# A change to a kernel

A Trainium2 kernel in raw Bass. Each change is traced through the code before it is run; then its result is given, and at the end why.

## The inputs

From the reference program:

~~~python
D_MODEL = 1024
BATCH = 1
SEQ = 256
DEPTH = 1
N_MEM = 256
EPS = 1e-6
HEAD_DIM = 64
DIL_PATTERNS = ((128, 1), (512, 4), (2048, 16))
N_GROUPS = len(DIL_PATTERNS)
ATTN_SLOTS = 4
ATTN_HEADS = N_GROUPS * ATTN_SLOTS
ATTN_WIDTH = ATTN_HEADS * HEAD_DIM
ATTN_OUT = ATTN_SLOTS * HEAD_DIM
ROT_DIM = HEAD_DIM // 4
ROPE_THETA = 500000.0
CONV_WIDTH = 768
CONV_K = 3
MEM_HEADS = 4
MEM_HEAD_DIM = 128
MEM_WIDTH = MEM_HEADS * MEM_HEAD_DIM
N_BRANCH = 3
IN_SIZES = (ATTN_WIDTH, ATTN_WIDTH, ATTN_WIDTH, CONV_WIDTH, CONV_WIDTH, CONV_WIDTH,
            MEM_WIDTH, N_BRANCH * D_MODEL)
IN_COLS = sum(IN_SIZES)
IN_SPLITS = tuple(int(c) for c in np.cumsum(IN_SIZES)[:-1])
N_EXPERT_GROUPS = 4
EXPERTS_PER_GROUP = 8
N_EXPERTS = N_EXPERT_GROUPS * EXPERTS_PER_GROUP
TOP_K = 2
EXPERT_FF = 512
MOE_BLOCK = 256
GRID_W = 64
CTX_LEN = 256
D_MIX = 2 * D_MODEL
SSD_WIDTH = D_MIX // 2
SSD_HEAD_DIM = 64
SSD_HEADS = SSD_WIDTH // SSD_HEAD_DIM
SSD_GROUPS = 2
SSD_STATE = 128
def setup_inputs(seed=0):
    out = dict(first_inputs(seed))
    for name, value in second_inputs(seed + 1).items():
        if name != "x":
            out[name + "_2"] = value
    return out
def setup_inputs(seed=0):
    import zlib
    import numpy as np
    out = dict(_drawn_inputs(seed))
    spreads = {}
    factors = {'g_mem': 8.0,
     'g_qn_attn': 6.019,
     'g_kn_attn': 4.198,
     'g_qn_mem': 8.0,
     'g_kn_mem': 4.044,
     'b_router_group': 23.408,
     'b_router_expert': 27.01,
     'ctx_2': 3.821,
     'c_ctx_2': 3.101,
     'b_ada_2': 3.05,
     'conv_b_ssd_2': 64.0,
     'd_skip_ssd_2': 64.0,
     'norm_w_ssd_2': 12.024,
     'norm_w_gdn_2': 2.727,
     'ln2_b_2': 2.856,
     'g_ffn': 3.724}
    for name, (base, spread) in spreads.items():
        noise = np.random.default_rng([zlib.crc32(name.encode()), seed]).standard_normal(out[name].shape)
        drawn = base * np.exp(spread * noise) if base else spread * noise
        out[name] = __import__('jax').numpy.asarray(drawn.astype(out[name].dtype))
    for name, factor in factors.items():
        out[name] = (out[name] * factor).astype(out[name].dtype)
    return out
~~~

## The kernel

This version passes the check below. Parts that the changes do not touch are left out, as marked.

~~~python
from contextlib import ExitStack
import concourse.bass as bass
import numpy as np
from concourse import mybir
F32 = mybir.dt.float32
I32 = mybir.dt.int32
ALU = mybir.AluOpType
ACT = mybir.ActivationFunctionType
AX = mybir.AxisListType
P = 128
D = 1024
KD = D // P
SEQ = 256
# ... lines 14 to 19 stand in the diff
EPS = 1e-6
LN_EPS = 1e-5
FAR = -1e30
# ... lines 23 to 25 left out
ROT = DH // 8
# ... lines 27 to 30 left out
CAP = 32
# ... lines 32 to 40 left out
SSD_HEADS, SSD_P, SSD_G, SSD_N = 16, 64, 2, 128
GDN_HEADS, GDN_DH = 8, 128
# ... lines 43 to 61 left out
        assert key not in self.at, key
# ... lines 63 to 72 left out
def expert_phases():
    phases = [("start", 0.0)]
    for e in range(EXPERTS):
# ... lines 76 to 79 left out
        if e % 4 == 1 and e // 4 + 1 < QUADS:
            phases.append((f"gather {e // 4 + 1}", 3.7))
        if e % 4 == 1 and e // 4:
# ... lines 83 to 99 stand in the diff
        if n == 1:
            phases.append(("decays", 1.0))
        if n == 3:
# ... lines 103 to 105 left out
    first = {"rows": 4.0, "gram": 4.0, "rep": 4.0, "kS": 10.0}
    return phases + [(f"{phase} {m}", first.get(phase, delta[phase]) if m == 0 else delta[phase])
                     for phase, m in delta_phases(range(4))]
def mixed_schedule():
    experts, context = expert_phases(), context_phases()
    total = sum(cost for _, cost in context)
    order, given, taken = [], 0.0, 0
    for i, (phase, _) in enumerate(experts):
# ... lines 114 to 122 left out
    before = ["in0", "in1", "in2", "in3", "in4", "in9", "mk0", "mk1"]
# ... lines 124 to 126 left out
    for stream, phase in schedule:
# ... lines 128 to 137 left out
    after = ["xb0", "xb1", "xb2", "k0", "k1", "v0", "v1", "q0", "q1", "gt0", "gt1", "z0", "z1"]
# ... lines 139 to 142 left out
def two_block_kernel(nc, a, out):
    before_experts, mixed_names, after_experts = weight_stream(SCHEDULE)
    ctx = ExitStack()
    with ctx:
# ... lines 147 to 154 left out
        ident, ones, upto, since, below, above, blk16, off_below, off_above, slot_row = (const[:, i, :] for i in range(10))
# ... lines 156 to 170 left out
        area = sb("area", [P, AREA])
# ... lines 172 to 199 left out
        S = at(28684, 3, 2, SEQ)
# ... lines 201 to 275 left out
        y_root = small(1, 768, NT, SSD_G)
# ... lines 277 to 287 left out
        qT = at(20096, GDN_HEADS, SEQ)
        y_ssd = at(12288, NT, D)
# ... lines 290 to 298 left out
        y_tmp = at(29568, 512)
        gate_silu = at(30080, NT, D)
        z_silu = at(32128, NT, D)
        ssd_gain = at(14336, D)
        def delta_buffers(wide, keys, triangle, MT_at, M2_at, U_at, T_at, K_at, QK_at, small_at):
            return {"spread": at(wide, 16, GDN_HEADS, 16), "rep": at(wide, 16, GDN_HEADS, 16), "XT": at(wide, GDN_HEADS, P),
                    "kT": at(keys, GDN_HEADS, P), "A": at(triangle, GDN_HEADS, P), "MT": at(MT_at, GDN_HEADS, P),
                    "M2T": at(M2_at, GDN_HEADS, P), "U": at(U_at, GDN_HEADS, P), "T": at(T_at, GDN_HEADS, P),
                    "M": at(K_at, GDN_HEADS, P), "k_rest": at(K_at, GDN_HEADS, P), "QK": [at(place, GDN_HEADS, P) for place in QK_at],
# ... lines 308 to 314 stand in the diff
        o_square = at(33152, D)
        yoT = at(8192, 2 * KD, SEQ)
        mod_rows = at(4096, 4, D)
# ... lines 318 to 324 left out
        order = TileOrder()
# ... lines 326 to 328 left out
        def wait_filled(eng, key):
            n, bank, _ = order.at[key]
            eng.wait_ge(filled, n + 1)
            return psum[:, bank, :]
        def drain_of(key):
            return drained[order.at[key][1]]
        def wait_drained(eng, key):
            _, bank, turn = order.at[key]
            eng.wait_ge(drained[bank], turn + 1)
        s = {name: sem(name) for name in (
# ... lines 339 to 345 left out
            "rest_gate_in", "rest_up_in", "rest_down_in", "rest_h2_turned", "rest_h2_ready", "dta_in", "xdt_ready",
            "x_ready", "x_scaled", "c_cleared", "c_cols_ready", "part_filled", "part_ready", "parts_ready",
            "out_done", "mod_in", "hctx_ready", "hlat_ready", "pads_ready", "conv_ready", "channels_ready", "abs_ready",
# ... lines 349 to 355 stand in the diff
            kind, i = name.rstrip("0123456789"), int(name[len(name.rstrip("0123456789")):] or 0)
            if name.startswith("w2"):
# ... lines 358 to 422 left out
        STEPS = ((0, 0, 0), (1, 0, 1), (0, 1, 1), (1, 1, 0), (0, 2, 2), (1, 2, 3), (0, 3, 3), (1, 3, 2))
        LATENT = range(4, 8)
        CHANNELS = ([(kind, i) for kind, n in (("xs", 8), ("bm", 2), ("k", 8), ("v", 8)) for i in range(n)],
# ... lines 426 to 432 stand in the diff
            if side and kind in ("bm", "cm", "q"):
                return {"bm": bmT, "cm": cmT, "q": qT}[kind][:, i, :]
# ... lines 435 to 477 left out
                nc.tensor.matmul(open_tile(("state", m, g)), bm[side][:, t, g * P:(g + 1) * P],
                                 x_rest[side][m % 2 if side == 0 else 0][:, g * 512:(g + 1) * 512],
                                 start=True, stop=True).then_inc(filled, 1)
        def gdn_pe(pe, steps, open_tile, transposes):
            for phase, m in delta_phases(steps):
                d, ci, c = STEPS[m]
                side, t = c // NT, c % NT
                tok, b, state = slice(t * P, (t + 1) * P), delta[side], gdn_state[d]
                def eight(key, h, lhs, rhs):
                    dst = open_tile((key, m, h))
                    for i in range(4):
                        last = nc.tensor.matmul(dst[:, i * P:(i + 1) * P], lhs(4 * h + i), rhs(4 * h + i), start=True, stop=True)
                    last.then_inc(filled, 1)
                def of(name):
                    return lambda head: b[name][:, head, :]
                if phase == "rows":
                    pe.wait_ge(s["kn_ready"], c + 1)
                    for h in range(2):
                        transposes(("gkT", m, h), [k_gdn[side][:, t, head * P:(head + 1) * P] for head in range(4 * h, 4 * h + 4)])
                    for h in range(2):
                        transposes(("gR", m, h), [cum[side][:, d, t, 16 + head:17 + head].to_broadcast([P, P])
                                                  for head in range(4 * h, 4 * h + 4)])
                if phase == "gram":
# ... lines 501 to 506 stand in the diff
                    pe.wait_ge(s["spread_ready"], m + 1)
                    columns = b["spread"].rearrange("p i h j -> p (i h j)")
                    for q in range(4):
                        nc.tensor.matmul(open_tile(("gRep", m, q)), blk16, columns[:, 512 * q:512 * q + 512],
                                         start=True, stop=True).then_inc(filled, 1)
                if phase == "kS" and ci:
                    for h in range(2):
                        wait_drained(pe, ("gS", m - 2, h))
                        eight("gK", h, of("kT"), lambda head: state[:, head, :])
                if phase == "M":
                    pe.wait_ge(s["XT_ready"], m + 1)
                    for h in range(2):
                        pe.wait_ge(s["off_ready"], 2 * m + h + 1)
                        eight("gM", h, of("XT"), of("A"))
                        eight("gMT", h, of("A"), of("XT"))
                if phase == "u":
                    for h in range(2):
                        if ci:
                            pe.wait_ge(s["r_ready"], 2 * (m - 2) + h + 1)
                            eight("gu", h, of("XT"), of("T"))
                        else:
                            pe.wait_ge(s["kv_ready"], 2 * m + h + 1)
                            eight("gu", h, of("XT"), of("U"))
                if phase == "M2":
                    for h in range(2):
                        wait_drained(pe, ("gM", m, h))
                        wait_drained(pe, ("gMT", m, h))
                        eight("gM2", h, of("M"), of("MT"))
                if phase == "t":
                    for h in range(2):
                        wait_drained(pe, ("gM2", m, h))
                        wait_drained(pe, ("gu", m, h))
                        eight("gT", h, of("M2T"), of("U"))
                if phase == "w":
# ... lines 541 to 552 stand in the diff
                        eight("gv", h, of("MT"), of("U"))
                if phase == "out":
                    for h in range(2):
                        wait_drained(pe, ("gv", m, h))
                        if side:
                            wait_drained(pe, ("gQK", m, h))
                            eight("go2", h, lambda head: b["QK"][m % 2][:, head, :], of("U"))
                        if ci < 3:
                            pe.wait_ge(s["k_rest_ready"], 2 * m + h + 1)
# ... lines 562 to 586 left out
        def second_block_pe(pe, open_tile, unit, used, transposes, product, tokens_by_weights, split_product):
# ... lines 588 to 604 left out
            def gate_tiles(steps_of):
                for kind, i, t in steps_of:
                    if t == 0:
                        gate_tiles.w, = unit(f"{kind}{i}")
# ... lines 609 to 614 stand in the diff
                    wait_drained(pe, ("turned", 1, n))
            for i, m in enumerate(LATENT):
                d, ci, c = STEPS[m]
                tok = slice((c - 2) * P, (c - 1) * P)
                dst = open_tile(("cb", m))
                for g in range(SSD_G):
                    last = nc.tensor.matmul(dst[:, g * P:(g + 1) * P], bmT[:, g, tok], cmT[:, g, tok], start=True, stop=True)
                last.then_inc(filled, 1)
                for q in range(4):
                    dst = open_tile(("ssd_rows", m, q))
                    for j in range(4):
                        last = nc.tensor.transpose(dst[:, j * P:(j + 1) * P],
                                                   cum[1][:, d, c - 2, 4 * q + j:4 * q + j + 1].to_broadcast([P, P]), ident)
                    last.then_inc(filled, 1)
                for g in range(SSD_G):
                    wait_drained(pe, ("state", m - 2, g))
# ... lines 631 to 637 stand in the diff
                    dst = open_tile(("y_inner", m, g))
                    for j in range(8):
                        h = 8 * g + j
# ... lines 641 to 651 left out
            def mod_sum(tile):
                pe.wait_ge(s["part_ready"], tile - MOD_FIRST + 1)
                if tile > MOD_FIRST:
                    pe.wait_ge(s["mod_drained"], tile - MOD_FIRST)
                nc.tensor.matmul(psum[:, 7, :], ad_pick[:, 0:1].to_broadcast([P, P]), ad_part, start=True, stop=True)\
                  .then_inc(s["mod_filled"], 1)
            def q_sums(t):
                pe.wait_ge(s["q_square_ready"], t + 1)
                dst = open_tile(("q_sums", t))
                for h in range(GDN_HEADS):
                    last = nc.tensor.matmul(dst[:, h:h + 1], q_square[:, h, :], ones[:, 0:1], start=True, stop=True)
# ... lines 663 to 669 stand in the diff
                        mod_sum(tile - 1)
                    if tile < 12:
                        mod_part(tile)
                if phase in ("M2 4", "M2 5"):
                    q_sums(int(phase[-1]) - 4)
            pe.wait_ge(s["y_ready"], NT * SSD_G)
            for src, rows in enumerate((y_ssd, o_gdn)):
                for t in ((0, 1), (1, 0))[src]:
                    if src:
                        pe.wait_ge(s["o_normed"], 2 - t)
# ... lines 680 to 705 left out
            for t in range(NT):
                pe.wait_ge(s["h_ffn_ready"], t + 1)
# ... lines 708 to 742 left out
        def cumulate_act(eng, side):
            eng.wait_ge(s["cum_ready"], side + 1)
            for rows in (cum_exp, total, rest):
                src = cum if rows is cum_exp else rows
                nc.scalar.activation(rows[side], src[side], ACT.Exp).then_inc(s["cum_exp"], 1)
# ... lines 748 to 774 left out
        def key_squares_act(eng, side):
# ... lines 776 to 778 left out
            for t in range(NT):
                for h in range(GDN_HEADS):
                    nc.scalar.activation(k_junk[side][:, t, h, :], k_gdn[side][:, t, h * P:(h + 1) * P],
                                         ACT.Square, accum_out=k_root[side][:, t, h:h + 1]).then_inc(s["k_sums"], 1)
        def gdn_act(eng, steps):
            for phase, m in delta_phases(steps):
# ... lines 785 to 810 left out
                if phase == "kS" and ci:
                    for h in range(2):
# ... lines 813 to 815 left out
                        for i in range(4):
                            head = 4 * h + i
                            ins = nc.scalar.activation(b["T"][:, head, :], src[:, i * P:(i + 1) * P], ACT.Copy,
                                                       scale=beta_cum[side][:, d, t, head:head + 1])
                        ins.then_inc(drain_of(("gK", m, h)), 1)
# ... lines 821 to 854 left out
        def second_block_act(eng, root, copy_out):
            columns_act(1, copy_out)
            decay_columns_act(eng, 1)
            for n in range(len(CHANNELS[1]) + 1):
# ... lines 859 to 861 left out
                    activate_act(eng, 1, n - 1)
                if n == 3:
                    decays_act(eng, 1)
# ... lines 865 to 874 stand in the diff
                if i == 0:
                    root(k_root[1])
            def part_out(tile):
                eng.wait_ge(s["part_filled"], tile - MOD_FIRST + 1)
# ... lines 879 to 885 stand in the diff
                    root(y_root)
                if phase == "u 6":
# ... lines 888 to 904 left out
        def decays_dve(eng, side, step, link):
# ... lines 906 to 910 left out
            v.tensor_tensor(raw[side][:, :, 32:48], src[:, :, 48:64],
                            gate_bias[:, 32:48].unsqueeze(1).to_broadcast([P, NT, 16]), ALU.add).then_inc(drain_of(("dta", side)), 1)
# ... lines 913 to 927 left out
        def cumulate_dve(eng, side, step):
# ... lines 929 to 933 left out
            v.tensor_tensor(rest[side], total[side], cum[side], ALU.subtract).then_inc(s["cum_ready"], 1)
        def beta_cum_dve(eng, side):
            eng.wait_ge(s["beta_ready"], side + 1)
            eng.wait_ge(s["cum_exp"], 3 * side + 3)
            for d in range(2):
                nc.vector.tensor_tensor(beta_cum[side][:, d, :, :], beta[side][:, :, 8 * d:8 * d + 8],
                                        cum_exp[side][:, d, :, 16:24], ALU.mult).then_inc(s["beta_cum_ready"], 1)
# ... lines 941 to 967 left out
        def ssd_state_dve(eng, m, link, spread):
            v = nc.vector
            d, ci, c = STEPS[m]
            side, t, state = c // NT, c % NT, ssd_state[STEPS[m][0]]
            for g in range(SSD_G):
                key = ("state", m, g)
                if ci:
# ... lines 975 to 977 left out
                    v.tensor_tensor(state[:, g, :], src, state[:, g, :], ALU.add).then_inc(drain_of(key), 1)
                else:
                    v.tensor_copy(state[:, g, :], wait_filled(eng, key)).then_inc(drain_of(key), 1)
        gdn_heads = lambda ap: ap.rearrange("p (h d) -> p h d", d=GDN_DH)
        def gdn_dve(eng, steps, link, spread):
            v = nc.vector
            for phase, m in delta_phases(steps):
# ... lines 985 to 990 left out
                if phase == "rows":
                    for which, clip in (("A", ALU.max), ("QK", ALU.min))[:1 + side]:
                        dst = b["A"] if which == "A" else b["QK"][m % 2]
                        for h, heads in halves:
                            src = four("gR", h)
                            for i in range(4):
                                ins = v.tensor_scalar(dst[:, 4 * h + i, :], src[:, i, :],
                                                      cum[side][:, d, t, 16 + 4 * h + i:17 + 4 * h + i], 0.0, ALU.subtract, clip)
                            if which == "A" and side:
                                ins.then_inc(s["gdn_clipped"], 1)
                            else:
                                ins.then_inc(drain_of(("gR", m, h)), 1)
                if phase == "gram":
                    for h, heads in halves:
                        eng.wait_ge(s["gdn_decay"], 2 * m + h + 1)
                        src = four("gKK", h)
                        for i in range(4):
                            head = 4 * h + i
                            ins = v.scalar_tensor_tensor(b["A"][:, head, :], src[:, i, :], beta[side][:, t, 8 * d + head:8 * d + head + 1],
                                                         b["A"][:, head, :], ALU.mult, ALU.mult)
                        ins.then_inc(drain_of(("gKK", m, h)), 1)
                    for h, heads in halves:
                        wait_drained(eng, ("gKK", m, h))
                    for q in range(4):
                        part = slice(32 * q, 32 * q + 32)
                        ins = v.tensor_copy(b["pairs"][part, :, :], b["A"][part, :, part])
                    link(ins)
                    link(v.tensor_scalar(b["rows"], b["pairs"][:, :, 0:16], odd_16[:, 0:1], None, ALU.mult))
                    link(v.scalar_tensor_tensor(b["rows"], b["pairs"][:, :, 16:32], odd_16[:, 1:2], b["rows"], ALU.mult, ALU.add))
                    if m not in (0, 4):
                        wait_filled(eng, ("gu", m - 1, 1))
# ... lines 1022 to 1031 stand in the diff
                        eng.wait_ge(s["kv_ready"], 2 * m + h + 1)
                        v.tensor_tensor(b["T"][:, heads, :], b["U"][:, heads, :], b["T"][:, heads, :], ALU.subtract).then_inc(s["r_ready"], 1)
# ... lines 1034 to 1040 stand in the diff
                if phase == "out":
                    for h, heads in halves:
                        if side:
                            dst = gdn_heads(o_gdn[:, t, 512 * h:512 * h + 512])
                            wait_drained(eng, ("go1", m, h))
# ... lines 1046 to 1048 left out
                        if ci < 3:
                            state, src = gdn_state[d][:, heads, :], four("gS", h)
                            if ci == 0:
                                v.tensor_copy(state, src).then_inc(drain_of(("gS", m, h)), 1)
                            else:
                                link(v.tensor_tensor(state, state, spread(total[side][:, d, t, 16 + 4 * h:20 + 4 * h], 4, P), ALU.mult))
                                v.tensor_tensor(state, src, state, ALU.add).then_inc(drain_of(("gS", m, h)), 1)
                yield f"{phase} {m}"
        def context_dve(eng, step, link, root_ask, root_take, spread):
# ... lines 1058 to 1074 left out
            for m in range(4):
# ... lines 1076 to 1080 left out
                if m == 0:
                    eng.wait_ge(s["k_sums"], NT * GDN_HEADS)
# ... lines 1083 to 1091 left out
        def second_block_dve(eng, step, link, root_mean, root_ask, root_take, square_sums, spread):
# ... lines 1093 to 1110 left out
                if is_turned(1, n):
                    wait_drained(eng, ("turned", 1, n))
# ... lines 1113 to 1118 stand in the diff
                if i == 0:
                    eng.wait_ge(s["k_sums"], 2 * NT * GDN_HEADS)
                    root_ask(k_root[1], 1.0)
                if i == 1:
                    root_take(k_root[1], "k_rooted")
                if i:
                    wait_filled(eng, ("y_inner", m - 1, 1))
                ins = v.tensor_tensor(ssd_heads(xdt), ssd_heads(xs[1][:, t, :]),
                                      spread(soft[1][:, t, 16 * d:16 * d + 16], SSD_HEADS, SSD_P), ALU.mult)
                ins.then_inc(s["xdt_ready"], 1)
                if ci < 3:
                    if i:
                        wait_filled(eng, ("state", m - 1, 1))
# ... lines 1132 to 1136 left out
                src = wait_filled(eng, key)[:, 0:2 * P].rearrange("p (g c) -> p g c", g=SSD_G)
                v.tensor_tensor(cb_mask, src, order_of, ALU.mult).then_inc(drain_of(key), 1)
                for q in range(4):
                    key = ("ssd_rows", m, q)
                    src = wait_filled(eng, key)
                    for j in range(4):
                        ins = v.tensor_scalar(att[:, q, j, :], src[:, j * P:(j + 1) * P],
                                              cum[1][:, d, t, 4 * q + j:4 * q + j + 1], 0.0, ALU.subtract, ALU.min)
                    ins.then_inc(drain_of(key), 1)
                for g in range(SSD_G):
# ... lines 1147 to 1151 left out
                    part = y_ssd[:, t, g * 512:(g + 1) * 512]
                    link(v.tensor_tensor(part, part, y_tmp, ALU.add))
                wait_drained(eng, ("cb", m))
                for q in range(4):
                    n += 1
                    eng.wait_ge(s["ssd_decay"], n)
# ... lines 1158 to 1163 stand in the diff
                    v.tensor_tensor(part, wait_filled(eng, key), part, ALU.add).then_inc(drain_of(key), 1)
                    wait_drained(eng, key)
                if ci < 3:
                    ssd_state_dve(eng, m, link, spread)
            def modulate(i):
                if i == MOD_FIRST:
                    eng.wait_ge(s["rows2_in"], 16)
                eng.wait_ge(s["mod_filled"], i - MOD_FIRST + 1)
# ... lines 1172 to 1185 stand in the diff
                v.scalar_tensor_tensor(y_ssd[:, t, part], y_ssd[:, t, part], y_root[:, t, g:g + 1],
                                       ssd_gain[:, part], ALU.mult, ALU.mult).then_inc(s["y_ready"], 1)
            def q_squares(t):
                v.tensor_tensor(q_square, qT[:, :, t * P:(t + 1) * P], qT[:, :, t * P:(t + 1) * P], ALU.mult)\
# ... lines 1190 to 1193 left out
            def o_squares(t):
                rows, junk = gdn_heads(o_gdn[:, t, :]), gdn_heads(o_square)
                link(v.tensor_tensor(junk, rows, rows, ALU.mult))
                link(v.tensor_reduce(o_root[:, t, :], junk, AX.X, ALU.add))
# ... lines 1198 to 1208 stand in the diff
                if phase == "M 5":
                    root_take(y_root)
                    q_squares(1)
                if phase == "M 6":
                    for t in range(NT):
                        wait_drained(eng, ("q_sums", t))
                    root_ask(q_root, 1.0)
                if phase == "M 7":
# ... lines 1217 to 1224 left out
            eng.wait_ge(s["gate_gain"], NT)
# ... lines 1226 to 1229 left out
            for t in (1, 0):
                if t == 0:
                    root_take(o_root[:, 0, :])
                rows = gdn_heads(o_gdn[:, t, :])
                link(v.tensor_tensor(o_root[:, t, :], o_root[:, t, :], q_root[:, t, :], ALU.mult))
                link(v.tensor_tensor(rows, rows, spread(o_root[:, t, :], 8, GDN_DH), ALU.mult))
                v.tensor_tensor(o_gdn[:, t, :], o_gdn[:, t, :], gate_silu[:, t, :], ALU.mult).then_inc(s["o_normed"], 1)
            def residual(key, t, half, gate):
                part, tmp = slice(half * WIDE, (half + 1) * WIDE), ffn_tmp[:, half, :]
                v.tensor_tensor(tmp, wait_filled(eng, (key, t, half)), mod_rows[:, gate, part], ALU.mult)\
# ... lines 1240 to 1244 left out
            def layer_norm(ss, gain, then):
# ... lines 1246 to 1252 left out
                for t in range(NT):
                    if t == 0:
                        eng.wait_ge(s["norm_in"], 16 * 4)
                    link(v.scalar_tensor_tensor(x[:, t, :], x[:, t, :], ss[:, t:t + 1], norm_rows[:, gain, :], ALU.mult, ALU.mult))
                    then(t, v.tensor_tensor(x[:, t, :], x[:, t, :], norm_rows[:, gain + 1, :], ALU.add))
            def modulated(t, ins):
                link(ins)
                link(v.tensor_tensor(h_ffn[:, t, :], x[:, t, :], mod_rows[:, 2, :], ALU.mult))
                v.tensor_tensor(h_ffn[:, t, :], h_ffn[:, t, :], mod_rows[:, 1, :], ALU.add).then_inc(s["h_ffn_ready"], 1)
            eng.wait_ge(s["mod_drained"], 12 - MOD_FIRST)
# ... lines 1263 to 1276 left out
            layer_norm(stats[:, 8:10], 2, lambda t, ins: ins.then_inc(s["x_ready"], 1))
        def normed_keys_pool(eng, g, side):
            eng.wait_ge(s["k_rooted"], side + 1)
# ... lines 1280 to 1287 left out
            eng.wait_ge(s["beta_cum_ready"], 2 * side + 2)
        def gdn_pool(eng, g, steps, link):
            for phase, m in delta_phases(steps):
                d, ci, c = STEPS[m]
                side, t = c // NT, c % NT
                b = delta[side]
                halves = [(h, slice(4 * h, 4 * h + 4), slice(512 * h, 512 * h + 512)) for h in range(2)]
                by_head = lambda ap: ap.unsqueeze(2).to_broadcast([P, 4, P])
                by_row = lambda ap: ap.unsqueeze(1).to_broadcast([P, 4, P])
                if phase == "rows" and side:
                    for h, heads, dims in halves:
                        part = b["QK"][m % 2][:, heads, :]
                        eng.wait_ge(s["gdn_decayT"], 2 * (m - 4) + h + 1)
# ... lines 1301 to 1306 stand in the diff
                            wait_filled(eng, ("gS", m - 1, h))
                        g.tensor_tensor(b["U"][:, heads, :], gdn_heads(v_gdn[side][:, t, dims]),
                                        by_head(beta[side][:, t, 8 * d + 4 * h:8 * d + 4 * h + 4]), ALU.mult).then_inc(s["kv_ready"], 1)
                if phase == "M2" and ci < 3:
                    for h, heads, dims in halves:
                        wait_filled(eng, ("gM2", m, h))
                        g.tensor_tensor(b["k_rest"][:, heads, :], gdn_heads(k_gdn[side][:, t, dims]),
                                        by_head(rest[side][:, d, t, 16 + 4 * h:20 + 4 * h]), ALU.mult).then_inc(s["k_rest_ready"], 1)
                if phase == "rep":
                    eng.wait_ge(s["spread_ready"], m + 1)
                    for h, heads, dims in halves:
                        part = b["A"][:, heads, :]
                        g.tensor_tensor(part, part, by_row((off_below, off_above)[d]), ALU.mult).then_inc(s["off_ready"], 1)
                    rep, Y, tmp = b["rep"], b["Y"], b["step"]
                    link(g.tensor_copy(Y, unit_16.unsqueeze(2).to_broadcast([P, 16, GDN_HEADS])))
                    for q in range(4):
                        wait_drained(eng, ("gRep", m, q))
                    for j in (range(15), range(15, 0, -1))[d]:
# ... lines 1325 to 1336 stand in the diff
                yield f"channel{n}"
                if n == 1:
                    yield "decays"
# ... lines 1340 to 1351 left out
        def second_block_pool(eng, g, link):
# ... lines 1353 to 1359 left out
            g.memset(pad[0], 0.0).then_inc(s["pads_ready"], 1)
            interleave(experts_pool(), context_pool(eng, g, link))
            eng.wait_ge(s["hlat_ready"], NT)
# ... lines 1363 to 1373 stand in the diff
                        wait_drained(eng, ("gt", i, t))
                    g.tensor_tensor(gdn_heads(gate_silu[:, t, :]), gdn_heads(gate_silu[:, t, :]),
                                    gdn_gain[:, :].unsqueeze(1).to_broadcast([P, GDN_HEADS, GDN_DH]), ALU.mult)\
                     .then_inc(s["gate_gain"], 1)
            for h in range(2):
                wait_filled(eng, ("go2", 7, h))
            eng.wait_ge(s["kv_ready"], 16)
            for i, name in enumerate(("ln1_g_2", "ln1_b_2", "ln2_g_2", "ln2_b_2")):
                eng.dma_start(norm_rows[:, i, :], a[name][0].partition_broadcast(P)).then_inc(s["norm_in"], 16)
            eng.wait_ge(s["h_ffn_ready"], NT)
# ... lines 1384 to 1408 left out
        def rest_pe(pe):
            for bank in range(8):
                pe.wait_ge(drained[bank], order.used[bank])
# ... lines 1412 to 1423 left out
            with pe.Fori(0, EXPERTS) as i:
                for t in range(NT):
                    rows = slice(t * P, (t + 1) * P)
# ... lines 1427 to 1476 left out
        def experts_pe(pe, open_tile, unit, used, transposes):
# ... lines 1478 to 1486 left out
            def wide(e, part):
                q, rows = e // 4, slice(CAP * (e % 4), CAP * (e % 4) + CAP)
# ... lines 1489 to 1572 left out
        def experts_act(eng, copy_out):
            def y_out(e):
                q, rows = e // 4, slice(CAP * (e % 4), CAP * (e % 4) + CAP)
# ... lines 1576 to 1608 left out
        def experts_dve(eng):
            v = nc.vector
            def y_out(e):
                q, rows = e // 4, slice(CAP * (e % 4), CAP * (e % 4) + CAP)
# ... lines 1613 to 1617 left out
                v.tensor_copy(y_quad[rows, q % 2, 3 * 256:4 * 256], src[3 * CAP:4 * CAP, 0:256]).then_inc(drain_of(("y", e)), 1)
# ... lines 1619 to 1652 left out
        def _(pe):
# ... lines 1654 to 1666 left out
            def transposes(key, sources, banks=None):
                t = open_tile(key, banks)
                for j, src in enumerate(sources):
                    rows, width = src.shape
# ... lines 1671 to 1755 left out
            def scores(j):
# ... lines 1757 to 1766 left out
                for i in range(2):
                    if kind < 3:
                        head = 4 * kind + pair + 2 * i
# ... lines 1770 to 1778 left out
            def values(j):
# ... lines 1780 to 1790 left out
                for i in range(2):
                    head = (4 * kind if kind < 3 else 0) + pair + 2 * i
# ... lines 1793 to 2001 left out
        def _(eng):
            steps, roots = [0], [0]
            v = nc.vector
            def step(ins):
                steps[0] += 1
                ins.then_inc(s["dve_step"], 1)
            def link(ins):
                step(ins)
                eng.wait_ge(s["dve_step"], steps[0])
            def root_ask(ss, n, eps=EPS):
                roots[0] += 1
                v.tensor_scalar(ss, ss, 1.0 / n, eps, ALU.mult, ALU.add).then_inc(s["root_asked"], 1)
            def root_take(ss, signal=None):
                eng.wait_ge(s["root_done"], roots[0])
                ins = v.reciprocal(ss, ss)
                if signal:
                    ins.then_inc(s[signal], 1)
# ... lines 2019 to 2023 left out
            def square_sums(src, junk, ss):
                link(v.tensor_tensor_reduce(junk, src, src, 1.0, 0.0, ALU.mult, ALU.add, ss))
            def spread(ap, *shape):
# ... lines 2027 to 2066 left out
            eng.wait_ge(s["dve_step"], steps[0])
# ... lines 2068 to 2081 left out
            for t in range(NT):
# ... lines 2083 to 2094 left out
                eng.wait_ge(s["dve_step"], steps[0])
                x1, x2 = heads[:, :, 0:ROT], heads[:, :, ROT:2 * ROT]
                tmp = squares[:, :, 0:4 * ROT].rearrange("p h (f r) -> p f h r", f=4)
# ... lines 2098 to 2101 left out
                eng.wait_ge(s["dve_step"], steps[0])
                step(v.tensor_tensor(x1, tmp[:, 0, :, :], tmp[:, 1, :, :], ALU.subtract))
                eng.wait_ge(s["dve_step"], steps[0])
                v.tensor_tensor(x2, tmp[:, 2, :, :], tmp[:, 3, :, :], ALU.add).then_inc(s["qk_ready"], 1)
            for t in range(NT):
# ... lines 2107 to 2117 left out
                eng.wait_ge(s["dve_step"], steps[0])
                v.tensor_tensor(heads[:, 4:8, :], heads[:, 4:8, :],
                                mem_gain[:, 1, :].unsqueeze(1).to_broadcast([P, 4, MEM_DH]), ALU.mult).then_inc(s["qk_ready"], 1)
            def logits(j):
# ... lines 2122 to 2126 left out
                if kind < 3:
                    rows = mask[:, t if kind == 0 else kind + 1, :]
# ... lines 2129 to 2135 left out
            def outputs(j):
# ... lines 2137 to 2142 left out
                else:
# ... lines 2144 to 2147 left out
                    v.tensor_tensor(o_mem[:, t, :].rearrange("p (h d) -> p h d", h=4)[:, pair:pair + 3:2, :], src,
                                    spread(rden, 2, MEM_DH), ALU.mult).then_inc(drain_of(key), 1)
# ... lines 2150 to 2174 left out
            for t in range(NT):
# ... lines 2176 to 2178 left out
                eng.wait_ge(s["dve_step"], steps[0])
                v.tensor_tensor(e, low.unsqueeze(1).to_broadcast([P, 3, 4]), m, ALU.subtract).then_inc(s["peaks_ready"], 1)
# ... lines 2181 to 2190 left out
                eng.wait_ge(s["dve_step"], steps[0])
# ... lines 2192 to 2194 left out
            for branch in (1, 0, 2):
                for t in range(NT):
                    for half in range(2):
# ... lines 2198 to 2204 left out
                        else:
# ... lines 2206 to 2208 left out
                            if branch == 2:
                                eng.wait_ge(s["dve_step"], steps[0])
# ... lines 2211 to 2241 left out
            v.tensor_tensor(r_log, src[:, 0:72].rearrange("p (t c) -> p t c", t=NT),
                            router_b[:, :].unsqueeze(1).to_broadcast([P, NT, 36]), ALU.add).then_inc(drain_of("router"), 1)
# ... lines 2244 to 2246 left out
            v.tensor_tensor(r_tmp[:, 0, :, 0:4], groups, spread(peak, NT, 4), ALU.subtract).then_inc(s["gate_logits"], 1)
            def first_of(values, top, out, n, signal=None):
# ... lines 2249 to 2252 left out
                ins = v.tensor_tensor(out, out, spread(r_col[:, 1, :], NT, n), ALU.is_equal)
                if signal:
                    ins.then_inc(s[signal], 1)
# ... lines 2256 to 2264 left out
            eng.wait_ge(s["dve_step"], steps[0])
# ... lines 2266 to 2309 left out
        def _(eng):
            g, steps = nc.gpsimd, [0]
            def link(ins):
                steps[0] += 1
                ins.then_inc(s["pool_step"], 1)
                eng.wait_ge(s["pool_step"], steps[0])
# ... lines 2316 to 2353 left out
        def _(sp):
            def load(name):
                for dst, (src, tiles) in zip(unit_views(name), unit_source(name)):
                    rows = src if len(src.shape) == 3 else src.rearrange("(k p) n -> p k n", p=P)
# ... lines 2358 to 2398 left out
~~~

## The check

Each version is built for the chip and then run in the instruction-level simulator with its race detector on. The run must end, and the outputs must be finite and agree with the reference within bounds. A version can fail by a data race, a semaphore race, a deadlock, NaN or inf, wrong values, a read of memory that it has not written, or a refusal by the build. The simulator fills memory that was never written with NaN and refuses most reads of bytes that still belong to an earlier tile.

## Change 1, to the kernel above

~~~diff
--- before.py
+++ after.py
@@ -14,6 +14,7 @@
 NT = SEQ // P
 MAIN, FIVE, THREE = (0, 1, 2, 3, 4, 5), (0, 1, 2, 3, 4), (5, 6, 7)
 CTX_GAP = 3
+STATE_FREE = ("rows", "gram", "rep", "cross", "expand")
 SLOTS = 6
 SLOT = 2048
 WIDE = 512
@@ -83,17 +84,17 @@
             phases.append((f"scatter {e // 4 - 1}", 3.5))
     return phases + [("end", 5.0)]
 def delta_phases(steps):
-    order = [(phase, steps[0]) for phase in ("rows", "gram", "rep")]
+    order = [(phase, steps[0]) for phase in STATE_FREE]
     for m in steps:
-        for phase in ("kS", "M", "rows", "u", "M2", "gram", "t", "w", "rep", "x", "v", "out"):
-            if phase not in ("rows", "gram", "rep"):
+        for phase in ("kS", "M", "rows", "u", "M2", "gram", "t", "w", "rep", "x", "v", "cross", "out", "expand"):
+            if phase not in STATE_FREE:
                 order.append((phase, m))
             elif m + 1 in steps:
                 order.append((phase, m + 1))
     return order
 def context_phases():
     delta = {"rows": 2.4, "gram": 2.0, "rep": 3.6, "kS": 1.9, "M": 3.8, "u": 1.9, "M2": 1.9, "t": 1.9, "w": 1.9, "x": 1.9,
-             "v": 1.9, "out": 1.9}
+             "v": 1.9, "out": 1.9, "cross": 0.0, "expand": 0.0}
     phases = []
     for n in range(28):
         phases.append((f"channel{n}", 4.0 if CTX_GAP <= n < 26 else 0.5))
@@ -308,7 +309,7 @@
                     "rows": at(small_at, GDN_HEADS, 16), "Y": at(small_at + 128, 16, GDN_HEADS), "step": at(small_at + 256, 16, GDN_HEADS),
                     "pairs": at(small_at + 384, GDN_HEADS, 32)}
         delta = [delta_buffers(26592, 28640, 29664, 30688, 31712, 20096, 32736, 21120, (), 33760),
-                 delta_buffers(8192, 16000, 17024, 10240, 11264, 26240, 27264, 28288, (25216, 32128), 15360)]
+                 delta_buffers(8192, 16000, 17024, 10240, 11264, 25216, 27264, 28288, (26240, 32128), 15360)]
         unit_16, odd_16 = stats[:, 24:40], stats[:, 40:42]
         o_tmp = [at(27264 + 512 * h, 4, P) for h in range(2)]
         q_square = at(33152, GDN_HEADS, P)
@@ -349,7 +350,7 @@
             "abs_exp", "one_ready", "one_ln", "beta_raw", "beta_ready", "rate_ready", "log_a_ready", "cum_ready", "cum_exp",
             "x_rest_ready", "ssd_decay", "att_ready", "kn_ready", "q_square_ready",
             "gdn_clipped", "gdn_decay", "gdn_decayT", "gdn_masked", "gdn_maskedT", "n_ready",
-            "one_plus_n", "off_ready", "spread_ready", "XT_ready", "r_ready", "kv_ready", "k_rest_ready", "k_sums", "gate_gain", "k_rooted", "y_ready", "o_normed", "mod_filled", "mod_drained", "rows2_in", "norm_in", "h_ffn_ready", "beta_cum_ready",
+            "one_plus_n", "off_ready", "spread_ready", "XT_ready", "Y_ready", "r_ready", "kv_ready", "k_rest_ready", "k_sums", "gate_gain", "k_rooted", "y_ready", "o_normed", "mod_filled", "mod_drained", "rows2_in", "norm_in", "h_ffn_ready", "beta_cum_ready",
             "gain_in")}
         PIECES = {j: 2 + j for j in range(10)}
         def unit_source(name):
@@ -426,7 +427,7 @@
                     [(kind, i) for kind, n in (("xs", 8), ("bm", 2), ("cm", 2), ("k", 8), ("v", 8), ("q", 8)) for i in range(n)])
         TURNED = ("xs", "bm", "k", "v")
         MOD_FIRST = 4
-        MOD_PHASES = ["gram 4", "rep 4", "kS 4", "v 4", "v 5", "v 6", "u 7", "w 7", "v 7"]
+        MOD_PHASES = ["cross 4", "expand 4", "kS 4", "v 4", "v 5", "v 6", "u 7", "w 7", "v 7"]
         GATES = [(kind, i, t) for kind in ("gt", "z") for i in range(2) for t in range(NT)]
         def channel_out(side, n):
             kind, i = CHANNELS[side][n]
@@ -501,6 +502,7 @@
                     for h in range(2):
                         wait_drained(pe, ("gkT", m, h))
                         eight("gKK", h, of("kT"), of("kT"))
+                if phase == "cross":
                     for h in range(2 if side else 0):
                         eight("gQK", h, of("kT"), lambda head: qT[:, head, tok])
                 if phase == "rep":
@@ -541,12 +543,12 @@
                     for h in range(2):
                         wait_drained(pe, ("gT", m, h))
                         eight("gw", h, of("M2T"), of("T"))
-                    for h in range(2 if side else 0):
-                        eight("go1", h, lambda head: qT[:, head, tok], lambda head: state[:, head, :])
                 if phase == "x":
                     for h in range(2):
                         wait_drained(pe, ("gw", m, h))
                         eight("gx", h, of("M2T"), of("U"))
+                    for h in range(2 if side else 0):
+                        eight("go1", h, lambda head: qT[:, head, tok], lambda head: state[:, head, :])
                 if phase == "v":
                     for h in range(2):
                         wait_drained(pe, ("gx", m, h))
@@ -609,6 +611,7 @@
                     tokens_by_weights((kind, i, t), hB[1], t, gate_tiles.w)
                     if t == NT - 1:
                         used(f"{kind}{i}")
+            delta_steps = gdn_pe(pe, LATENT, open_tile, transposes)
             pe.wait_ge(s["cum_exp"], 6)
             for n in range(12):
                 if is_turned(1, n):
@@ -631,7 +634,14 @@
                 for g in range(SSD_G):
                     nc.tensor.matmul(open_tile(("y_state", m, g)), cmT[:, g, tok], ssd_state[d][:, g, :], start=True, stop=True)\
                       .then_inc(filled, 1)
-                gate_tiles(GATES[2 * i:2 * i + 2])
+                if i == 3:
+                    assert next(delta_steps) == "rows 4"
+                    gate_tiles(GATES[6:7])
+                    assert next(delta_steps) == "gram 4"
+                    gate_tiles(GATES[7:8])
+                    assert next(delta_steps) == "rep 4"
+                else:
+                    gate_tiles(GATES[2 * i:2 * i + 2])
                 pe.wait_ge(s["xdt_ready"], i + 1)
                 for g in range(SSD_G):
                     pe.wait_ge(s["att_ready"], 4 * i + 2 * g + 2)
@@ -663,7 +673,7 @@
                 last.then_inc(filled, 1)
             for bank in THREE:
                 pe.wait_ge(drained[bank], order.used[bank])
-            for phase in gdn_pe(pe, LATENT, open_tile, transposes):
+            for phase in delta_steps:
                 if phase in MOD_PHASES:
                     tile = MOD_FIRST + MOD_PHASES.index(phase)
                     if tile > MOD_FIRST:
@@ -865,10 +875,13 @@
                 if n == 8:
                     cumulate_act(eng, 1)
             key_squares_act(eng, 1)
+            delta_steps = gdn_act(eng, LATENT)
             for i, m in enumerate(LATENT):
                 for q in range(4):
                     wait_drained(eng, ("ssd_rows", m, q))
                     nc.scalar.activation(att[:, q, :, :], att[:, q, :, :], ACT.Exp).then_inc(s["ssd_decay"], 1)
+                if i == 3:
+                    assert next(delta_steps) == "rows 4"
                 for kind, half, t in GATES[2 * i:2 * i + 2]:
                     dst = {"z": z_silu, "gt": gate_silu}[kind]
                     copy_out((kind, half, t), dst[:, t, half * WIDE:(half + 1) * WIDE], func=ACT.Silu)
@@ -879,7 +892,7 @@
                 if tile > MOD_FIRST:
                     eng.wait_ge(s["mod_filled"], tile - MOD_FIRST)
                 nc.scalar.copy(ad_part, psum[:, 6, :]).then_inc(s["part_ready"], 1)
-            for phase in gdn_act(eng, LATENT):
+            for phase in delta_steps:
                 if phase in MOD_PHASES and MOD_FIRST + MOD_PHASES.index(phase) < 12:
                     part_out(MOD_FIRST + MOD_PHASES.index(phase))
                 if phase == "u 4":
@@ -1022,10 +1035,18 @@
                     rows = b["rows"].rearrange("p h j -> p (h j)")
                     v.tensor_tensor(b["spread"].rearrange("p i h j -> p i (h j)"), rows.unsqueeze(1).to_broadcast([P, 16, P]),
                                     unit_16.unsqueeze(2).to_broadcast([P, 16, P]), ALU.mult).then_inc(s["spread_ready"], 1)
+                if phase == "cross":
                     for h, heads in halves if side else ():
                         key, part = ("gQK", m, h), b["QK"][m % 2][:, heads, :]
                         eng.wait_ge(s["gdn_maskedT"], 2 * (m - 4) + h + 1)
                         v.tensor_tensor(part, four("gQK", h), part, ALU.mult).then_inc(drain_of(key), 1)
+                if phase == "expand":
+                    eng.wait_ge(s["Y_ready"], m + 1)
+                    for head in range(GDN_HEADS):
+                        ins = v.tensor_tensor(b["XT"][:, head, :].rearrange("p (g j) -> p g j", j=16),
+                                              b["Y"][:, :, head].unsqueeze(1).to_broadcast([P, 8, 16]),
+                                              blk16.rearrange("p (g j) -> p g j", j=16), ALU.mult)
+                    ins.then_inc(s["XT_ready"], 1)
                 if phase == "kS" and ci:
                     for h, heads in halves:
                         wait_drained(eng, ("gK", m, h))
@@ -1034,7 +1055,7 @@
                 for name, key, sign in (("w", "gw", ALU.add), ("x", "gx", ALU.add), ("v", "gv", ALU.subtract)):
                     for h, heads in halves if phase == name else ():
                         v.tensor_tensor(b["U"][:, heads, :], b["U"][:, heads, :], four(key, h), sign).then_inc(drain_of((key, m, h)), 1)
-                if phase == "w" and side:
+                if phase == "x" and side:
                     for h, heads in halves:
                         v.tensor_tensor(o_tmp[h], four("go1", h), spread(cum_exp[1][:, d, t, 16 + 4 * h:20 + 4 * h], 4, P), ALU.mult)\
                          .then_inc(drain_of(("go1", m, h)), 1)
@@ -1113,6 +1134,7 @@
             for t in range(NT):
                 step(v.tensor_tensor(ssd_heads(y_ssd[:, t, :]), ssd_heads(xs[1][:, t, :]), spread(d_skip[:, :], SSD_HEADS, SSD_P), ALU.mult))
             n = 0
+            delta_steps = gdn_dve(eng, LATENT, link, spread)
             for i, m in enumerate(LATENT):
                 d, ci, c = STEPS[m]
                 t = c - 2
@@ -1158,6 +1180,9 @@
                     v.tensor_tensor(att[:, q, :, :], att[:, q, :, :],
                                     cb_mask[:, q // 2, :].unsqueeze(1).to_broadcast([P, 4, P]), ALU.mult)\
                      .then_inc(s["att_ready"], 1)
+                if i == 3:
+                    assert next(delta_steps) == "rows 4"
+                    assert next(delta_steps) == "gram 4"
                 for g in range(SSD_G):
                     key = ("y_inner", m, g)
                     part = y_ssd[:, t, g * 512:(g + 1) * 512]
@@ -1172,14 +1197,12 @@
                 dst = mod_rows[:, (i - MOD_FIRST) // 2, (i % 2) * WIDE:(i % 2 + 1) * WIDE]
                 v.scalar_tensor_tensor(dst, psum[:, 7, :], 1.0 if i in (8, 9) else 0.0, dst, ALU.add, ALU.add)\
                  .then_inc(s["mod_drained"], 1)
-            def gated_y():
-                for t in range(NT):
-                    for i in range(2):
-                        wait_drained(eng, ("z", i, t))
-                    link(v.tensor_tensor(y_ssd[:, t, :], y_ssd[:, t, :], z_silu[:, t, :], ALU.mult))
-                    for g in range(SSD_G):
-                        square_sums(y_ssd[:, t, g * 512:(g + 1) * 512], y_tmp, y_root[:, t, g:g + 1])
-                root_ask(y_root, 512)
+            def gated_y(t):
+                for i in range(2):
+                    wait_drained(eng, ("z", i, t))
+                link(v.tensor_tensor(y_ssd[:, t, :], y_ssd[:, t, :], z_silu[:, t, :], ALU.mult))
+                for g in range(SSD_G):
+                    square_sums(y_ssd[:, t, g * 512:(g + 1) * 512], y_tmp, y_root[:, t, g:g + 1])
             def normed_y(t, g):
                 eng.wait_ge(s["gain_in"], 16)
                 part = slice(g * 512, (g + 1) * 512)
@@ -1198,11 +1221,14 @@
                 for _ in range(2):
                     link(v.tensor_tensor(o_root[:, t, :], o_root[:, t, :], q_root[:, t, :], ALU.mult))
                 root_ask(o_root[:, t, :], GDN_DH)
-            for phase in gdn_dve(eng, LATENT, link, spread):
+            for phase in delta_steps:
                 if phase in MOD_PHASES[1:]:
                     modulate(MOD_FIRST + MOD_PHASES.index(phase) - 1)
-                if phase == "rep 4":
-                    gated_y()
+                if phase == "cross 4":
+                    gated_y(0)
+                if phase == "rows 5":
+                    gated_y(1)
+                    root_ask(y_root, 512)
                     q_squares(0)
                 if phase in ("M2 4", "M2 5"):
                     q_sums(int(phase[-1]) - 4)
@@ -1301,6 +1327,8 @@
                         g.tensor_tensor(part, part, by_row((upto, since)[d]), ALU.mult).then_inc(s["gdn_maskedT"], 1)
                 if phase == "kS":
                     for h, heads, dims in halves:
+                        if m == 4:
+                            wait_filled(eng, ("y_inner", 7, 1))
                         if m not in (0, 4):
                             wait_filled(eng, ("go2" if side else "gS", m - 1, h))
                         if 4 < m < 7:
@@ -1325,12 +1353,10 @@
                         left = (slice(j + 1, 16), slice(0, j))[d]
                         n = left.stop - left.start
                         link(g.tensor_tensor(tmp[:, 0:n, :], rep[:, left, :, j], Y[:, j:j + 1, :].to_broadcast([P, n, GDN_HEADS]), ALU.mult))
-                        link(g.tensor_tensor(Y[:, left, :], Y[:, left, :], tmp[:, 0:n, :], ALU.subtract))
-                    for head in range(GDN_HEADS):
-                        ins = g.tensor_tensor(b["XT"][:, head, :].rearrange("p (g j) -> p g j", j=16),
-                                              Y[:, :, head].unsqueeze(1).to_broadcast([P, 8, 16]),
-                                              blk16.rearrange("p (g j) -> p g j", j=16), ALU.mult)
-                    ins.then_inc(s["XT_ready"], 1)
+                        ins = g.tensor_tensor(Y[:, left, :], Y[:, left, :], tmp[:, 0:n, :], ALU.subtract)
+                        if n > 1:
+                            link(ins)
+                    ins.then_inc(s["Y_ready"], 1)
                 yield f"{phase} {m}"
         def context_pool(eng, g, link):
             for n in range(len(CHANNELS[0]) + 2):
@@ -1363,11 +1389,13 @@
             g.memset(pad[1], 0.0).then_inc(s["pads_ready"], 1)
             g.tensor_scalar(x[:, :, :], x[:, :, :], ALPHA, None, ALU.mult).then_inc(s["x_scaled"], 1)
             normed_keys_pool(eng, g, 1)
+            delta_steps = gdn_pool(eng, g, LATENT, link)
+            assert next(delta_steps) == "rows 4"
             wait_filled(eng, GATES[-1])
             eng.dma_start(mod_rows.rearrange("p i d -> p (i d)"), a["b_ada_2"][0, 2 * D:6 * D].partition_broadcast(P))\
                .then_inc(s["rows2_in"], 16)
             eng.dma_start(ssd_gain, a["norm_w_ssd_2"][0].partition_broadcast(P)).then_inc(s["gain_in"], 16)
-            for phase in gdn_pool(eng, g, LATENT, link):
+            for phase in delta_steps:
                 if phase in ("u 5", "u 6"):
                     t = int(phase[-1]) - 5
                     for i in range(2):
~~~

### Trace

1. Hunks in order.
- `STATE_FREE` adds "cross" and "expand". `delta_phases` puts cross(m+1) before out(m) and expand(m+1) after it. `context_phases` gives both cost 0.0.
- `delta[1]`: U moves 26240 to 25216, QK[0] 25216 to 26240.
- New semaphore `Y_ready`. `MOD_PHASES` starts with "cross 4", "expand 4".
- PE: gQK moves to "cross"; go1 moves from "w" to "x"; rows/gram/rep 4 run inside SSD trip i == 3, between the two halves of the last gate pair.
- Act: rows 4 inside i == 3. DVE: rows 4 and gram 4 inside i == 3, before y_inner.
- DVE: gQK product in "cross"; XT built in "expand"; o_tmp in "x"; `gated_y(t)` split over "cross 4" and "rows 5".
- Pool: kS 4 waits for y_inner 7; the last subtract carries `Y_ready`; rows 4 precedes the `GATES[-1]` wait.

2. Phase order. For range(4): rows0, gram0, rep0, cross0, expand0; then kS0, M0, rows1, u0, M2 0, gram1, t0, w0, rep1, x0, v0, cross1, out0, expand1. At m = 3, `m + 1 in steps` is false, so nothing extra is appended. `delta` has both keys, so the cost lookup finds every phase. The interleaver's body is partly left out; each engine's generator yields one name per phase, as shown for DVE and Pool.

3. Y and XT. Does DVE overwrite `rep` while Pool reads it, both being at `wide`? For d = 0, j = 14 gives left 15:16 and n = 1; for d = 1, j = 1 gives 0:1 and n = 1. The multiply, the last reader of `rep`, is always linked. Only the last subtract is unlinked, and it carries `Y_ready`. DVE waits for m + 1: 1 at m = 0, 5 at m = 4, 8 at m = 7, with one increment per step. PE reads `spread` for gRep, and Pool waited for gRep drained, so that read is over. XT has a writer in order.

4. Next round. Could Pool's `tensor_copy(Y, ...)` of rep(m+1) overwrite Y while expand(m) still reads it? Pool first waits for `spread_ready` m + 2. DVE increments that in gram(m+1), after expand(m) and after linked instructions that complete later; the Trainium skill gives VectorE a strict FIFO queue. The new spread also overwrites XT(m); `wait_filled(eng, ("gu", m - 1, 1))` still stands before it, and gu is XT's last reader. PE waits for `XT_ready` at M, incremented once per m. For rep 4, the earlier context steps use `delta[0]`. The operands of the moved product are SBUF fp32 with a broadcast middle dimension, legal on VectorE.

5. QK in "cross". gQK(m+1) reads kT, overwritten only in rows(m+2), whose gkT fill follows gQK on PE. `gdn_maskedT` 2*(m-4)+h+1 comes from Pool rows, earlier in every order. PE's out(m) still waits for gQK(m) drained, and cross(m) precedes it. On DVE, cross(m+1) sits between v(m) and out(m); PE's order is the same, so there is no crossed wait.

6. go1 in "x". o_tmp at 27264 and 27776 lies on T. T's reader gw fills before gx, and go1 follows gx on PE; DVE writes o_tmp after go1 filled. It drains gx before it waits for go1, and PE's v needs only gx. State is updated in out(m), later than go1(m). The PE queue does not lock against DVE.

7. Trip i == 3. STEPS[4] = (0,2,2), so PE waits for `kn_ready` 3. That needs `k_rooted` 2, taken at i == 1. PE then fills gkT, gR, z(1,0), gKK, z(1,1), gRep, y_inner. Act: four exps of `att`, rows 4, then the two z copies. DVE: four masked `att` products, rows 4, gram 4, y_inner. Act's rows 4 needs DVE's clips; DVE's clips need `ssd_decay`, given before. DVE's gram 4 needs `gdn_decay` from Act's rows 4 and gKK; gKK may need a bank from z(1,0), which Act copies after rows 4 without needing gram. gRep needs `spread_ready` 5 from gram 4. If y_inner 7 takes a gRep bank, Act frees it in rep 4, which follows its z copies and waits for nothing after y_inner on the printed lines. No cycle is visible.

8. Memory written early. Which live buffers meet the early writes? QK[0] is 26240 to 27264, A 17024 to 18048, kT 16000 to 17024, small buffers 15360 to 16000, spread 8192 to 10240. Printed neighbours: y_ssd 12288 to 14336, ssd_gain 14336 to 15360, qT 20096 to 22144, y_tmp 29568 to 30080, gate_silu 30080 to 32128, z_silu 32128 to 34176. None overlaps. U at 25216 is held until y_inner 7 is filled by the new Pool wait, which fits an SSD operand lying there.

9. Spread against weights. Six slots of 2048 words would end at 12288, so spread may lie in a weight slot while z(1,1) is still to be read. The placement of z1's slots, and of `att`, `xdt` and `hB`, is left out. No printed line makes z1 meet word 8192, so this stays an open risk and not a finding.

10. gated_y. QK[1] is 32128 to 33152, exactly z_silu row t = 0. `gated_y(0)` runs after "cross 4" with its product linked; DVE writes QK[1] in rows 5, later. q_square at 33152 is z_silu row t = 1; `q_squares(0)` follows `gated_y(1)`. `root_ask(y_root, 512)` comes after rows 5, before u 4, where Act takes it; asks keep the order k, y, q. PE needs q_square only at "M2 4", after rows 5.

11. Modulation. PE: cross 4 runs part 4; expand 4 runs sum 4 and part 5; kS 4 waits for `mod_drained` 1. DVE's expand 4 runs `modulate(4)` after `rows2_in` 16, which Pool issues before its rep 4. Nine names give tiles 4 to 12, as before. The `THREE` wait now counts a gRep tile of rep 4 too, on bank 5; its drain by Act does not need PE to go past it.

12. Weighing. Every traced count and order closes. The riskiest new access is the early write of `delta[1]` in trip 3, with U held by `wait_filled(eng, ("y_inner", 7, 1))`, and the spread write as the unproved part. The forecast is a pass; if it fails, a data race on the early buffers is likeliest.

Verdict before the run: it passes the check (chance of passing: 72 in 100).

### Result

The version passed the check.

## Why change 1 passed

A near version failed with a data race:

~~~text
RaceCondition: Single-core race (core 0)
READ(area) without proper synchronization with prior op WRITE(area) which is DVE instruction #1167, but this READ is only synchronized with DVE instructions through #1166.
Prior Instruction I-10864 : DVE TensorTensor out=[dt.float32@area_set+33152:[[35760, 128], [1, 1024]]] in=[dt.float32@area_set+20096:[[35760, 128], [256, 8], [1, 128]], dt.float32@area_set+20096:[[35760, 128], [256, 8], [1, 128]]] op=AluOpType.mult  update:S[q_square_ready]++1
[cut]
~~~

From that version to this one:

~~~diff
--- before.py
+++ after.py
@@ -1227,9 +1227,8 @@
                 if phase == "cross 4":
                     gated_y(0)
-                if phase == "expand 4":
-                    q_squares(0)
                 if phase == "rows 5":
                     gated_y(1)
                     root_ask(y_root, 512)
+                    q_squares(0)
                 if phase in ("M2 4", "M2 5"):
                     q_sums(int(phase[-1]) - 4)
~~~

The place that the near version broke is the split of `gated_y` into two calls. `z_silu = at(32128, NT, D)` puts row t = 1 at words 33152 to 34176, and `q_square = at(33152, GDN_HEADS, P)` is those same 1024 words. So `q_squares(0)` may write only after `gated_y(1)` has read that row. In this version "rows 5" runs `gated_y(1)`, then `root_ask(y_root, 512)`, then `q_squares(0)`; the product that reads `z_silu[:, t, :]` is under `link`, whose wait on `dve_step` ends the read before the write issues.

The near version ran `q_squares(0)` at "expand 4", while `gated_y(1)` stayed at "rows 5". Its message names the write: a DVE multiply into `area_set+33152`, 1024 wide, of the operand at 20096 (`qT`) with itself, updating `q_square_ready`. The reader is not printed; likely it is the DVE product of `gated_y(1)`, since PE's q_sums waits for `q_square_ready`. Only the place of `q_squares(0)` differs.

The rule comes from the message: a read must be synchronized with the prior write, and if the reader is DVE, as is likely, that holds on the same engine too. The Trainium skill likewise says that VectorE's DRAIN does not make a same-engine read-after-write safe. There program order alone would also feed squares of q into the gate (not run).

On a chip. No chip run of this version is shown, and a pass in the simulator leaves that open.

The trace in hindsight. One statement in step 1 is false: on PE only gram 4 runs between the two halves of the last gate pair, while rows 4 comes before z(1,0) and rep 4 after z(1,1), as step 7 has it; nothing later rested on it. Step 10 decided it: it put `q_square` on row t = 1 of `z_silu` and found that `q_squares(0)` follows `gated_y(1)`, the very order that the near version broke. Step 12 named other accesses as riskiest, the early writes of `delta[1]` in trip 3, spread among them, with U held back by the Pool wait. Steps 7, 8 and 9 rested partly on left-out lines: who drains gRep, which SSD operand lies at 25216, and where the weight slots lie. The pass settles for the simulator the doubt of step 9 about spread against the z1 weights, the bank question of step 7, and that the Pool wait on `("y_inner", 7, 1)` is enough for U.

To carry over. When a change splits or moves a read of a buffer that shares its words with a scratch tile, compute both word ranges and check that the scratch tile's first write comes after a completed wait on the last read, even on one engine.
